# A change to a kernel

A Trainium2 kernel in raw Bass. Each change is traced through the code before it is run; then its result is given, and at the end why.

## The inputs

From the reference program:

~~~python
D_MODEL = 2048
BATCH = 1
SEQ = 256
DEPTH = 1
CTX_LEN = 256
GRID_W = 64
EPS = 1e-6
F32 = jnp.float32
S5_WIDTH = D_MODEL // 2
S5_GROUP = 16
S5_GROUPS = S5_WIDTH // S5_GROUP
S5_STATE = 64
SCAN_CHUNK = 128
LRU_WIDTH = D_MODEL // 2
LRU_HEADS = 16
LRU_BLOCK = LRU_WIDTH // LRU_HEADS
LRU_C = 8.0
CONV_W = 4
CONV_PAD_LO = (CONV_W - 1) // 2
CONV_PAD_HI = CONV_W - 1 - CONV_PAD_LO
N_KEYS = 128
N_EXPERTS = N_KEYS * N_KEYS
PEER_HEADS = 8
PEER_TOPK = 16
PEER_DKEY = 256
PEER_HALF = PEER_DKEY // 2
TOKEN_BLOCK = 128
IN_WIDTH = S5_WIDTH + 2 * LRU_WIDTH + 2 * D_MODEL
kernel_name = 'hybrid_s5_rglru_peer_dit'
~~~

The reference program's inputs, by name, type and shape:

~~~text
x: float32 [1, 256, 2048]
c: float32 [1, 2048]
ctx: float32 [1, 256, 2048]
c_ctx: float32 [2048]
w_ada: float32 [1, 2048, 12288]
b_ada: float32 [1, 12288]
g_norm1: float32 [1, 2048]
w_in: float32 [1, 2048, 7168]
s5_a_re: float32 [1, 2, 64, 64]
s5_a_im: float32 [1, 2, 64, 64]
s5_log_dt: float32 [1, 2, 64]
s5_b_re: float32 [1, 2, 64, 64, 16]
s5_b_im: float32 [1, 2, 64, 64, 16]
s5_c_re: float32 [1, 2, 64, 16, 64]
s5_c_im: float32 [1, 2, 64, 16, 64]
s5_d: float32 [1, 1024]
s5_w_glu: float32 [1, 1024, 1024]
lru_conv_w: float32 [1, 4, 1024]
lru_conv_b: float32 [1, 1024]
lru_lambda: float32 [1, 2, 1024]
lru_w_r: float32 [1, 2, 16, 64, 64]
lru_b_r: float32 [1, 2, 1024]
lru_w_i: float32 [1, 2, 16, 64, 64]
lru_b_i: float32 [1, 2, 1024]
w_proj_a: float32 [1, 1024, 2048]
w_proj_b: float32 [1, 1024, 2048]
w_out: float32 [1, 2048, 2048]
g_norm2: float32 [1, 2048]
peer_w_query: float32 [1, 2048, 2048]
peer_sub_keys: float32 [1, 2, 128, 128]
peer_u: float32 [1, 16384, 2048]
peer_v: float32 [1, 16384, 2048]
g_final: float32 [2048]
~~~

## The kernel

This version passes the check below. Parts that the changes do not touch are left out, as marked.

~~~python
from contextlib import ExitStack
import numpy as np
import concourse.bass as bass
from concourse import mybir
F32 = mybir.dt.float32
U32 = mybir.dt.uint32
ALU = mybir.AluOpType
ACT = mybir.ActivationFunctionType
AX = mybir.AxisListType
P = 128
D = 2048
T = 256
KD = D // P
W = D // 2
KW = W // P
# ... lines 16 to 20 left out
G, H, N, Q = 64, 16, 64, 8
NC = 2 * T // Q
NL = T // Q
GS = 4
# ... lines 25 to 31 stand in the diff
NV, NDIAG = 5, 6
EARLY_HEADS = 5
# ... lines 34 to 39 left out
def build(nc, t):
    ctx = ExitStack()
    with ctx:
        def sb(name, shape, dt=F32, stack=ctx):
            return stack.enter_context(nc.sbuf_tensor(name, shape, dt))[(slice(None),) * len(shape)]
        def sem(name):
            return ctx.enter_context(nc.semaphore(name))
        gates_dram = nc.dram_tensor("gates_dram", (2 * KD, P, T), F32, kind="Internal").ap()
        mods_dram = nc.dram_tensor("mods_dram", (2, 6 * D), F32, kind="Internal").ap()
        u_dram = nc.dram_tensor("u_dram", (KW, P, Q, NC), F32, kind="Internal").ap()
        y_dram = nc.dram_tensor("y_dram", (Q, H, G, NL), F32, kind="Internal").ap()
# ... lines 51 to 57 stand in the diff
        w_pb = t["w_proj_b"].rearrange("a (k p) n -> a p k n", p=P)[0]
        w_out = t["w_out"].rearrange("a (k p) n -> a p k n", p=P)[0]
        w_q = t["peer_w_query"].rearrange("a (k p) n -> a p k n", p=P)[0]
        acc_full, acc_free = sem("acc_full"), sem("acc_free")
        unit_done, ada_used = sem("unit_done"), sem("ada_used")
        fin_full, fin_used = sem("fin_full"), sem("fin_used")
        out_full, out_used = sem("out_full"), sem("out_used")
# ... lines 65 to 127 stand in the diff
        x = s if signal is None else signal
        count[id(x)] = count.get(id(x), 0) + 1
# ... lines 130 to 137 stand in the diff
        ps = st.enter_context(nc.psum_tensor("ps", [P, 8, 512], F32))[:, :, :]
        crow = sb("crow", [2 * KD, P])
        prow = sb("prow", [88, P])
        mrow = sb("mrow", [48, P])
# ... lines 142 to 152 stand in the diff
        lsm = sb("lsm", [P, 8, 16])
        sp8 = sb("sp8", [P, 16])
        bd = mT[:, 0:KW, :].rearrange("p t (x c) -> p t x c", x=2)
        bd2 = mT[:, KW:KD, :].rearrange("p t (x c) -> p t x c", x=2)
        yl = mT[:, 0:KW, :]
        zu = sb("zu", [P, 2, Q, NC])
        U = nT[:, :, 0:T].rearrange("p k (g c) -> p k g c", g=GS)
# ... lines 160 to 165 stand in the diff
        kzero = sb("kzero", [H, G, H])
        Cc = sb("Cc", [P, 2, G, H])
        Bb = sb("Bb", [P, 2, G, H])
        eb = sb("eb", [P, 2, G, 8])
        ea = sb("ea", [P, 2, G, 8])
        dT = sb("dT", [H, G])
        notfirst = sb("notfirst", [P, NC])
        big = sb("big", [P, 14656])
        xt = [big[:, i * D:(i + 1) * D] for i in range(4)]
# ... lines 175 to 177 left out
        btmp = big[:, 4 * D + 2320:4 * D + 2320 + 2 * G * H].rearrange("p (r g h) -> p r g h", r=2, g=G)
# ... lines 179 to 190 left out
        M = take(2 * 2 * GS * Q * H).rearrange("p (b r g n h) -> p b r g n h", b=2, r=2, g=GS, n=Q)
        Mt = take(GS * Q * H).rearrange("p (g n h) -> p g n h", g=GS, n=Q)
        PB = take(2 * GS * P).rearrange("p (r g s h) -> p r g s h", r=2, g=GS, s=Q)
        PBt = take(GS * P).rearrange("p (g s h) -> p g s h", g=GS, s=Q)
        PT = take(2 * 2 * GS * P).rearrange("p (b r g n) -> p b r g n", b=2, r=2, g=GS)
# ... lines 196 to 212 left out
        id0, id_ready = sem("id0"), sem("id_ready")
        x_in = [sem(f"x_in{i}") for i in range(4)]
        rows_in, s5_in, b_in = sem("rows_in"), sem("s5_in"), sem("b_in")
        bd_zero, bd_in = sem("bd_zero"), sem("bd_in")
        silu_sig, silu_done, tr_setup, cols_done = sem("silu_sig"), sem("silu_done"), sem("tr_setup"), sem("cols_done")
        tr_s5, s5cols = sem("tr_s5"), sem("s5cols")
# ... lines 219 to 230 stand in the diff
            sem("lru_done"))
        u_out, u_in, zu_free = sem("u_out"), sem("u_in"), sem("zu_free")
# ... lines 233 to 238 left out
        s5_setup, ssb_read = sem("s5_setup"), sem("ssb_read")
        k_copied, mi_done, rot_done = sem("k_copied"), sem("mi_done"), sem("rot_done")
        gg_done, yb_done, sg_done, ya_done, sgate_done = (sem("gg_done"), sem("yb_done"), sem("sg_done"),
# ... lines 242 to 252 stand in the diff
                sp.wait_ge(y_full, s - 1)
            kv = kst.rearrange("p g n h -> p g (n h)")
            for i in range(Q):
                sp.dma_start(Tz[i * H:(i + 1) * H, s % 2], kv[0:H, :, (Q - 1 - i) * H:(2 * Q - 1 - i) * H])\
                  .then_inc(t_in[s % 2], 16)
        @block.sync
        def _(sp):
            crow_v = crow[:, :]
            sp.dma_start(crow_v[0:KD], t["c"].rearrange("a (k p) -> (a k) p", p=P)).then_inc(rows_in, 16)
            sp.dma_start(crow_v[KD:2 * KD], t["c_ctx"].rearrange("(k p) -> k p", p=P)).then_inc(rows_in, 16)
            sp.dma_start(prow[0:32], t["lru_conv_w"].rearrange("a w (k p) -> (a w k) p", p=P)).then_inc(rows_in, 16)
            sp.dma_start(prow[32:40], t["lru_conv_b"].rearrange("a (k p) -> (a k) p", p=P)).then_inc(rows_in, 16)
            sp.dma_start(prow[40:56], t["lru_lambda"].rearrange("a d (k p) -> (a d k) p", p=P)).then_inc(rows_in, 16)
            sp.dma_start(prow[56:72], t["lru_b_r"].rearrange("a d (k p) -> (a d k) p", p=P)).then_inc(rows_in, 16)
# ... lines 267 to 278 stand in the diff
            link = stepper(pool, pool_s)
            pool.memset(ident[:], 0.0).then_inc(id0, 1)
            pool.wait_ge(id0, 1)
            pool.affine_select(out=ident[:], in_=ident[:], compare_op=ALU.not_equal, fill=1.0, base=0,
                               pattern=[[-1, P]], channel_multiplier=1).then_inc(id_ready, 1)
# ... lines 284 to 286 left out
            for d in range(2):
                src = t["s5_log_dt"][0, d:d + 1, :].to_broadcast([N, G])
                pool.dma_start(sm[d * N:(d + 1) * N, 0, :], src).then_inc(s5_in, 16)
            pool.dma_start(dnat, t["s5_d"].rearrange("a (g h) -> (a g) h", h=H)).then_inc(s5_in, 16)
            for r, name in enumerate(("s5_c_re", "s5_c_im")):
# ... lines 292 to 317 stand in the diff
                    pool.dma_start(U[s * H:(s + 1) * H, :, g, :], src).then_inc(u_in, 16)
            def build_pb(s):
                g = slice(s * GS, (s + 1) * GS)
                pr, pi = (pP[:, r, g, :].unsqueeze(3).to_broadcast([P, GS, Q, H]) for r in range(2))
# ... lines 322 to 338 left out
            def rotations(s):
# ... lines 340 to 352 left out
                for r in range(2):
                    ins = pool.tensor_tensor(Rt[:, r], notfirst[:].unsqueeze(1).to_broadcast([P, GS, NC]),
                                             sm[:, 11, g].unsqueeze(2).to_broadcast([P, GS, NC]), ALU.mult)
                    if r == 0:
                        link(ins)
                    else:
# ... lines 359 to 364 stand in the diff
            imaginary_product(1)
            for s in range(NSTAGE + 2):
                if 2 <= s < NSTAGE:
# ... lines 368 to 370 left out
                if s >= 2:
                    pool.wait_ge(ysb_done, s - 1)
                    r = s - 2
# ... lines 374 to 388 stand in the diff
                    pool.wait_ge(fin_used, 3 * (c - 1))
                for x in range(2):
                    pool.dma_start(sgate[:, c % 2, x].rearrange("p (k n) -> p k n", k=2),
                                   gates_dram[x * KD + 2 * c:x * KD + 2 * c + 2].rearrange("k p n -> p k n"))\
                        .then_inc(sgate_in[c % 2], 16)
        @block.scalar
        def _(act):
            link = stepper(act, act_s)
            for i in range(4):
                src = (t["ctx"] if i < 2 else t["x"])[0, (i % 2) * P:(i % 2 + 1) * P, :]
                act.dma_start(xt[i], src).then_inc(x_in[i], 16)
            act.wait_ge(rows_in, 16 * 7)
            act.activation(crow_sig, crow[:, :], ACT.Sigmoid).then_inc(silu_sig, 1)
            for i in range(4):
                act.wait_ge(x_in[i], 16)
                act.activation(sqt, xt[i], ACT.Square, accum_out=xss[:, i:i + 1]).then_inc(ss_done, 1)
# ... lines 405 to 408 left out
            act.activation(lsm[:, 1], lsm[:, 0], ACT.Exp, scale=-1.0).then_inc(lexp, 1)
            act.wait_ge(re_done, 1)
            act.activation(sm[:, 6, :], sm[:, 4, :], ACT.Tanh, scale=0.5).then_inc(tanh_done, 1)
            act.wait_ge(th_done, 1)
            act.activation(sm[:, 8, :], sm[:, 7, :], ACT.Sin).then_inc(sin_done, 1)
            act.activation(sm[:, 9, :], sm[:, 7, :], ACT.Sin, scale=0.5).then_inc(sin_done, 1)
            act.wait_ge(ms_done, 1)
            act.activation(xss[:, 4:8], xss[:, 4:8], ACT.Sqrt).then_inc(rstd_done, 1)
# ... lines 417 to 432 stand in the diff
                    act.wait_ge(lru_done, k - 2)
                for n in range(4):
# ... lines 435 to 442 left out
                for d in range(2):
                    act.wait_ge(et_done, 4 * k + d + 1)
                    act.activation(rt[:, b, d, :], rt[:, b, d, :], ACT.Tanh, scale=sp8[:, 8 * d + k:8 * d + k + 1])\
                        .then_inc(et_done, 1)
            def roots(k):
                act.wait_ge(q_ready, k + 1)
# ... lines 449 to 458 stand in the diff
                    act.activation(vraw[:, i % 2, T:2 * T].rearrange("p (w r) -> p w r", r=ROWS),
                                   ps[:, i % 2, T:2 * T].rearrange("p (r w) -> p w r", w=GRID_W), ACT.Copy)\
                        .then_inc(acc_free, 1)
                else:
                    k = i - KW
                    if k >= 2:
                        act.wait_ge(u_out, 16 * (k - 1))
                    act.activation(zu[:, k % 2], ps[:, i % 2, :].rearrange("p (c s) -> p s c", s=Q), ACT.Copy)\
                        .then_inc(acc_free, 1)
                if 1 <= i <= KW:
# ... lines 469 to 474 stand in the diff
                    act.wait_ge(s_full, s - 1)
                act.activation(PT[:, s % 2].rearrange("p r g n -> p r (g n)"), ps[:, 4:6, :], ACT.Copy)\
                    .then_inc(pt_done, 1)
            def evac_kst(s):
# ... lines 479 to 481 left out
                for x in range(2):
                    act.activation(kst[0:H, :, Q * x:Q * x + Q - 1, :],
                                   ps[0:H, 2 + x, 0:GS * (Q - 1) * H].rearrange("p (g n h) -> p g n h", g=GS, h=H),
                                   ACT.Copy).then_inc(k_copied, 1)
# ... lines 486 to 488 left out
            def evac_s(s):
# ... lines 490 to 494 left out
                act.activation(o_[0:N], v[0:N], ACT.Copy).then_inc(ssb_done, 1)
                for h_ in range(2):
                    c = slice(h_ * NL, (h_ + 1) * NL)
                    act.activation(o_[N:P, :, c], v[N:P, :, c][:, :, ::-1], ACT.Copy).then_inc(ssb_done, 1)
# ... lines 499 to 503 left out
                    .then_inc(ysb_done, 1)
            for k in range(KW):
# ... lines 506 to 532 stand in the diff
                for g in range(8):
                    act.dma_start(z5[g * H:(g + 1) * H, k], y_dram[:, :, k * 8 + g, :].rearrange("s h c -> h s c"))\
                        .then_inc(z5_in, 16)
            for s in range(NSTAGE + 2):
# ... lines 537 to 541 left out
                if s >= 2:
                    evac_y(s - 2)
# ... lines 544 to 555 stand in the diff
                act.wait_ge(acc_full, L0 + k + 1)
                if k >= 2:
                    act.wait_ge(ya_done, k - 1)
                act.activation(sg[:, k % 2], ps[:, k % 2, 0:T], ACT.Sigmoid).then_inc(acc_free, 1)
        @block.vector
        def _(v):
# ... lines 562 to 565 left out
            def step(ins):
                link_base[0] += 1
                ins.then_inc(dve, 1)
# ... lines 569 to 579 stand in the diff
            v.tensor_copy(scol[:, :, 0:2], ps[:, 2, 0:32].rearrange("p (j k) -> p k j", j=2)).then_inc(cols_done, 1)
            step(v.tensor_copy(pcol[:], ps[:, 2, 32:120]))
            step(v.tensor_copy(bcol[:], ps[:, 2, 128:176]))
# ... lines 583 to 604 left out
            s_ = lambda i: sm[:, i, :]
# ... lines 606 to 623 left out
            EM, R1, CM, CS, XR, XI, CR, CI, DEN = 10, 11, 12, 13, 14, 15, 16, 17, 18
# ... lines 625 to 646 left out
            def cmul(o_re, o_im, ar, ai, br, bi, t1, t2):
                step(tt(t1, ai, bi, ALU.mult))
                step(tt(t2, ar, bi, ALU.mult))
                step(tt(o_re, ar, br, ALU.mult))
# ... lines 651 to 667 stand in the diff
                step(v.tensor_copy(dst[:, 0, :, 1], base_re))
                step(v.tensor_copy(dst[:, 1, :, 1], base_im))
                for j in range(2, n):
                    cmul(dst[:, 0, :, j], dst[:, 1, :, j], dst[:, 0, :, j - 1], dst[:, 1, :, j - 1], base_re, base_im,
# ... lines 672 to 687 left out
            for i in range(3):
# ... lines 689 to 712 stand in the diff
                step(v.tensor_copy(pwq[N:P, r], pw[N:P, r, :, 1:Q + 1][:, :, ::-1]))
                step(v.tensor_copy(pP[0:N, r], pw[0:N, r, :, 0:Q][:, :, ::-1]))
                step(v.tensor_copy(pP[N:P, r], pw[N:P, r, :, 0:Q]))
            def conv(k):
                v.wait_ge(acc_free, V0 + k + 1)
                if k >= 4:
                    v.wait_ge(g_full, 4 * (k - 3))
                src, dst = vraw[:, k % 2], xc[:, k % 4]
# ... lines 721 to 723 left out
                for j in (0, 2, 3):
                    lo, hi = max(0, 1 - j), max(0, j - 1)
# ... lines 726 to 740 left out
            def scans(k):
# ... lines 742 to 751 left out
                tt(yl[:, k], rt[:, b, 0, T:2 * T], rt[:, b, 1, T:2 * T], ALU.add).then_inc(lru_done, 1)
                v.wait_ge(lru_done, k + 1)
            for i in range(KW + 3):
                if i < KW:
                    conv(i)
                if 2 <= i <= KW + 1:
# ... lines 758 to 763 stand in the diff
                c_r, c_i = (Cc[:, r, g, :].unsqueeze(2).to_broadcast([P, GS, Q, H]) for r in range(2))
# ... lines 765 to 771 left out
                tt(M[:, b, 1], M[:, b, 1], Mt, ALU.subtract).then_inc(m_done, 1)
# ... lines 773 to 828 left out
        def _(pe):
            pe.wait_ge(id_ready, 1)
            pe.wait_ge(silu_done, 1)
            pe.transpose(ps[:, 2, 0:32], crow[:], ident[0:32, 0:32]).then_inc(tr_setup, 1)
            pe.transpose(ps[:, 2, 32:120], prow[:], ident[0:88, 0:88]).then_inc(tr_setup, 1)
            pe.wait_ge(mrow_in, 16 * 2)
            pe.transpose(ps[:, 2, 128:176], mrow[:], ident[0:48, 0:48]).then_inc(tr_setup, 1)
# ... lines 836 to 838 left out
            pe.transpose(ps[0:H, 3, 2 * G:3 * G], dnat, ident[0:G, 0:G]).then_inc(tr_s5, 1)
            for r in range(2):
                for k in range(KW):
# ... lines 842 to 879 stand in the diff
                pe.wait_ge(s5_setup, 4)
                for g in range(G):
                    for r in range(2):
                        last = pe.matmul(ps[0:H, 4 + g // 32, (g % 32) * H:(g % 32 + 1) * H], Bb[:, r, g, :],
# ... lines 884 to 922 stand in the diff
            def s5_params(s):
# ... lines 924 to 930 left out
                for g in range(GS):
                    for r in range(2):
                        for x, part in ((1, slice(0, N)), (0, slice(N, P))):
                            last = pe.matmul(ps[0:H, 2 + x, g * nk:(g + 1) * nk], Bb[part, r, s * GS + g, :],
# ... lines 935 to 941 left out
                for r in range(2):
                    for g in range(GS):
                        last = pe.transpose(ps[:, 4 + r, g * P:(g + 1) * P], PB[:, r, g].rearrange("p s h -> p (s h)"),
                                            ident[:])
                last.then_inc(x_full, 1)
            def s5_states(s):
# ... lines 948 to 951 left out
                for r in range(2):
                    for g in range(GS):
                        last = pe.matmul(ps[:, 6, (r * GS + g) * NC:(r * GS + g + 1) * NC], PT[:, s % 2, r, g, :],
                                         U[:, s, g, :], start=True, stop=True)
                last.then_inc(s_full, 1)
            def s5_out(s):
# ... lines 958 to 963 left out
                for g in range(GS):
                    pe.matmul(out[g], Tz[:, b, g, :], U[:, s, g, NL:2 * NL], start=(g == 0), stop=False,
                              skip_group_check=True)
                    for r in range(2):
                        last = pe.matmul(out[g], M[:, b, r, g].rearrange("p n h -> p (n h)"), Hs[:, b, r, g, :],
                                         start=False, stop=(g == GS - 1 and r == 1), skip_group_check=True)
# ... lines 970 to 996 stand in the diff
                    for k in range(KW):
                        last = pe.matmul(ps[:, a % 2, 0:T], w[:, k, j * P:(j + 1) * P],
                                         z5[:, k].rearrange("p s c -> p (s c)"), start=(k == 0), stop=(k == KW - 1))
                    last.then_inc(acc_full, 1)
            pe.wait_ge(acc_free, L0 + KW)
            pe.wait_ge(ysb_done, NSTAGE)
            for c in range(D // COLS):
                if c >= 3:
                    pe.wait_ge(fin_used, 3 * (c - 2))
                if c == 0:
# ... lines 1007 to 1014 stand in the diff
                                             y[:, k], start=(k == 0), stop=(k == KW - 1))
                    last.then_inc(fin_full, 1)
def peer(nc, t, sem, w_ring, ident, mT, units, load_unit, unit, unit_done, out_full, out_used, q_full, q_used,
         mods_dram):
    first = len(units) - 2 * 2 * (D // COLS)
# ... lines 1020 to 1022 left out
    with ExitStack() as st:
        def sb(name, shape, dt=F32):
            return st.enter_context(nc.sbuf_tensor(name, shape, dt))[(slice(None),) * len(shape)]
        ps = st.enter_context(nc.psum_tensor("ps2", [P, 8, 512], F32))[:, :, :]
# ... lines 1027 to 1030 left out
        rows = sb("rows", [P, 4, D])
# ... lines 1032 to 1080 left out
        def _(sp):
# ... lines 1082 to 1094 left out
        def _(pool):
# ... lines 1096 to 1123 left out
        def _(act):
# ... lines 1125 to 1183 left out
        def _(v):
            n = [0]
            def step(ins):
                n[0] += 1
                ins.then_inc(dve3, 1)
                v.wait_ge(dve3, n[0])
# ... lines 1190 to 1257 left out
            def add_experts(i):
                v.wait_ge(v_used, (i + 1) * HEADS * K)
                acc = ps[:, 4 * i:4 * i + 4, :].rearrange("p c n -> p (c n)")
# ... lines 1261 to 1387 left out
~~~

## The check

Each version is built for the chip and then run in the instruction-level simulator with its race detector on. The run must end, and the outputs must be finite and agree with the reference within bounds. A version can fail by a data race, a semaphore race, a deadlock, NaN or inf, wrong values, a read of memory that it has not written, or a refusal by the build. The simulator fills memory that was never written with NaN and refuses most reads of bytes that still belong to an earlier tile. The race detector takes semaphore waits and drains, with what follows from them, as order. Queue order serves between TensorE's matmuls and transposes, except in the row-tile case below; on another engine it does not order a compute instruction's write after an earlier compute instruction's read, whatever the distance. It also counts as data races, when nothing orders them, two engines on one PSUM bank and 32-partition quadrant, reads included; two matmuls from different row tiles of one tiling mode into one bank and quadrant; and two Pool instructions in which different Q7 cores both read or both write the same 16 partitions, the cores being counted from each operand's start partition. A wait on an engine's compute instruction covers its earlier compute instructions. Most reads of SBUF or PSUM bytes last written under another tensor's name are refused, padding included.

## Change 1, to the kernel above

~~~diff
--- before.py
+++ after.py
@@ -25,7 +25,8 @@
 NSTAGE = G // GS
 NLAG = 2 * Q - 1
 COLS = 256
-ADA = 512
+FIRST_CHUNKS = (1, 0)
+LATE_CHUNKS = (2, 3, 4, 5)
 UK = 8
 RING = 5
 NKEYS, HEADS, TOPK = 128, 8, 16
@@ -51,7 +52,6 @@
         w_ring = sb("w_ring", [P, RING, UK, COLS])
         ident = sb("ident", [P, P])
         mT = sb("mT", [P, KD, T])
-        w_ada = t["w_ada"].rearrange("a (k p) n -> a p k n", p=P)[0]
         w_in = t["w_in"].rearrange("a (k p) n -> a p k n", p=P)[0]
         w_glu = t["s5_w_glu"].rearrange("a (k p) n -> a p k n", p=P)[0]
         w_pa = t["w_proj_a"].rearrange("a (k p) n -> a p k n", p=P)[0]
@@ -65,63 +65,79 @@
         q_full, q_used = sem("q_full"), sem("q_used")
         w_in_sem = [sem(f"w_landed{i}") for i in range(RING)]
         units = []
-        n_done = [0]
-        def plan_pair(w, c, s, count):
-            n_done[0] += 1
-            units.append((w[:, 0:UK, c * COLS:(c + 1) * COLS], unit_done, n_done[0]))
-            units.append((w[:, UK:KD, c * COLS:(c + 1) * COLS], s, count))
-        acc = 0
-        n_ada = [0]
-        def plan_ada(q, count):
-            for x in range(4):
-                src = w_ada[:, 4 * x:4 * x + 4, q * ADA:(q + 1) * ADA]
-                if x < 3:
-                    n_ada[0] += 1
-                    units.append((src, ada_used, n_ada[0]))
-                else:
-                    units.append((src, acc_full, count))
-        for q in range(8):
-            acc += 1
-            plan_ada(q, acc)
-        for first in (W // COLS, 0):
-            for c in range(W // COLS):
-                acc += 2
-                plan_pair(w_in, first + c, acc_full, acc)
+        freed_by, uses = [None] * RING, [0] * RING
+        def plan(src, slot, freed):
+            uses[slot] += 1
+            units.append((src, slot, freed_by[slot], uses[slot]))
+            freed_by[slot] = freed
+            return len(units) - 1
+        n_pairs, n_ada = [0], [0]
+        def plan_ada(chunk, k, slot):
+            n_ada[0] += 1
+            return plan(t["w_ada"][0, k * P:(k + 1) * P, chunk * D:(chunk + 1) * D], slot, (ada_used, n_ada[0]))
+        def first_half(w, c, slot):
+            n_pairs[0] += 1
+            return plan(w[:, 0:UK, c * COLS:(c + 1) * COLS], slot, (unit_done, n_pairs[0]))
+        def second_half(w, c, slot, s, count):
+            return plan(w[:, UK:KD, c * COLS:(c + 1) * COLS], slot, (s, count))
+        ada_at = [plan_ada(c, k, (KD * i + k) % RING) for i, c in enumerate(FIRST_CHUNKS) for k in range(KD)]
+        late = [(c, k) for c in LATE_CHUNKS for k in range(KD)]
+        wide = [W // COLS + c for c in range(W // COLS)] + list(range(W // COLS))
+        after_wide = [2 * W // COLS + c for c in range(W // COLS)] + [3 * W // COLS + s for s in range(NSTAGE)]
+        pairs = wide + after_wide
+        turn = (2, 0, 1)
+        pair_at = [[0, 0] for _ in pairs]
+        def plan_first(n, slot):
+            pair_at[n][0] = first_half(w_in, pairs[n], slot)
+        def plan_second(n, slot):
+            pair_at[n][1] = second_half(w_in, pairs[n], slot, acc_full, 2 * n + 2)
+        plan_first(0, turn[0])
+        plan_second(0, turn[1])
+        ada_at += [plan_ada(*late[x], 3 + x) for x in range(2)]
+        for n in range(len(wide)):
+            plan_first(n + 1, turn[(2 * n + 2) % 3])
+            ada_at += [plan_ada(*late[8 * n + x], 3 + x % 2) for x in range(2, 8)]
+            plan_second(n + 1, turn[(2 * n + 3) % 3])
+            if n + 1 < len(wide):
+                ada_at += [plan_ada(*late[8 * n + 8 + x], 3 + x) for x in range(2)]
+        n_slot = [2]
+        def next_slot():
+            n_slot[0] = (n_slot[0] + 1) % RING
+            return (n_slot[0] + RING - 1) % RING
+        for n in range(len(wide) + 1, len(pairs)):
+            plan_first(n, next_slot())
+            plan_second(n, next_slot())
+        glu_at = []
+        acc = 2 * len(pairs)
         for c in range(W // COLS):
             acc += 2
-            plan_pair(w_in, 2 * W // COLS + c, acc_full, acc)
-        for s in range(NSTAGE):
-            acc += 2
-            plan_pair(w_in, 3 * W // COLS + s, acc_full, acc)
-            acc += 2
-            plan_ada(8 + s, acc - 1)
-        for c in range(W // COLS):
-            acc += 2
-            units.append((w_glu[:, :, c * COLS:(c + 1) * COLS], acc_full, acc))
+            glu_at.append(plan(w_glu[:, :, c * COLS:(c + 1) * COLS], next_slot(), (acc_full, acc)))
         NFIN = D // COLS
+        fin_at = []
         for c in range(NFIN):
-            units.append((w_pa[:, :, c * COLS:(c + 1) * COLS], fin_full, 2 * c + 1))
-            units.append((w_pb[:, :, c * COLS:(c + 1) * COLS], fin_full, 2 * c + 2))
-        for c in range(NFIN):
-            plan_pair(w_out, c, out_full, c + 1)
-        for c in range(NFIN):
-            plan_pair(w_q, c, q_full, c + 1)
+            for x, w in enumerate((w_pa, w_pb)):
+                fin_at.append(plan(w[:, :, c * COLS:(c + 1) * COLS], next_slot(), (fin_full, 2 * c + 1 + x)))
+        for w, s in ((w_out, out_full), (w_q, q_full)):
+            for c in range(NFIN):
+                first_half(w, c, next_slot())
+                second_half(w, c, next_slot(), s, c + 1)
         def load_unit(eng, u):
-            if u >= RING:
-                eng.wait_ge(units[u - RING][1], units[u - RING][2])
-            slot = w_ring[:, u % RING]
-            if units[u][0].shape[1] == 4:
-                slot = ada_view(slot)
-            eng.dma_start(slot, units[u][0]).then_inc(w_in_sem[u % RING], 16)
+            src, slot, freed, _ = units[u]
+            if freed is not None:
+                eng.wait_ge(freed[0], freed[1])
+            dst = w_ring[:, slot]
+            if len(src.shape) == 2:
+                dst = row_view(dst)
+            eng.dma_start(dst, src).then_inc(w_in_sem[slot], 16)
         def unit(pe, u):
-            pe.wait_ge(w_in_sem[u % RING], 16 * (u // RING + 1))
-            return w_ring[:, u % RING]
-        mixer(nc, t, ctx, sem, w_ring, ident, mT, units, load_unit, unit, acc_full, acc_free, unit_done,
-              ada_used, fin_full, fin_used, mods_dram, u_dram, y_dram, gates_dram)
+            pe.wait_ge(w_in_sem[units[u][1]], 16 * units[u][3])
+            return w_ring[:, units[u][1]]
+        mixer(nc, t, ctx, sem, w_ring, ident, mT, units, load_unit, unit, (ada_at, pair_at, glu_at, fin_at),
+              acc_full, acc_free, unit_done, ada_used, fin_full, fin_used, mods_dram, u_dram, y_dram, gates_dram)
         peer(nc, t, sem, w_ring, ident, mT, units, load_unit, unit, unit_done,
              out_full, out_used, q_full, q_used, mods_dram)
-def ada_view(slot):
-    return slot.rearrange("p k n -> p (k n)").rearrange("p (k n) -> p k n", n=ADA)
+def row_view(slot):
+    return slot.rearrange("p k n -> p (k n)")
 def stepper(eng, s):
     count = {}
     def link(ins, signal=None):
@@ -130,8 +146,9 @@
         ins.then_inc(x, 1)
         eng.wait_ge(x, count[id(x)])
     return link
-def mixer(nc, t, ctx, sem, w_ring, ident, mT, units, load_unit, unit, acc_full, acc_free, unit_done,
+def mixer(nc, t, ctx, sem, w_ring, ident, mT, units, load_unit, unit, places, acc_full, acc_free, unit_done,
           ada_used, fin_full, fin_used, mods_dram, u_dram, y_dram, gates_dram):
+    ada_at, pair_at, glu_at, fin_at = places
     with ExitStack() as st:
         def sb(name, shape, dt=F32):
             return st.enter_context(nc.sbuf_tensor(name, shape, dt))[(slice(None),) * len(shape)]
@@ -142,11 +159,9 @@
         scol = sb("scol", [P, KD, 32])
         pcol = sb("pcol", [P, 88])
         bcol = sb("bcol", [P, 48])
-        mcol = sb("mcol", [P, 2, KD, 2])
-        sel = sb("sel", [P, 2])
+        mcol = sb("mcol", [P, 2, 4, 4, 2])
         nscale = sb("nscale", [P, 2, KD])
         nshift = sb("nshift", [P, 2, KD])
-        modst = sb("modst", [1, 2, ADA])
         crow_sig = sb("crow_sig", [2 * KD, P])
         nT = sb("nT", [P, KD, 2 * T])
         xss = sb("xss", [P, 8])
@@ -160,6 +175,7 @@
         sqt = nT.rearrange("p k n -> p (k n)")[:, 0:D]
         part = zu.rearrange("p b s c -> p b (s c)")
         gst = sb("gst", [P, 2, 2, T])
+        mod_rows = gst.rearrange("p b x n -> p b (x n)")
         sm = sb("sm", [P, 20, G])
         pP = sb("pP", [P, 2, G, Q])
         pwq = sb("pwq", [P, 2, G, Q])
@@ -219,12 +235,13 @@
         ss_done, ms_done, rstd_done, xn_done = sem("ss_done"), sem("ms_done"), sem("rstd_done"), sem("xn_done")
         dt_done, re_done, tanh_done, th_done, sin_done = (sem("dt_done"), sem("re_done"), sem("tanh_done"),
                                                            sem("th_done"), sem("sin_done"))
-        sel_ready, sel_done = sem("sel_ready"), sem("sel_done")
+        mod_free, sel_done, nt_raw = sem("mod_free"), sem("sel_done"), sem("nt_raw")
         bb_ready, kz_full, kz_done = sem("bb_ready"), sem("kz_full"), sem("kz_done")
         gst_out, sgate_in = [sem("gst_out0"), sem("gst_out1")], [sem("sgate_in0"), sem("sgate_in1")]
         gt_done = sem("gt_done")
         labs, lexp, sp_done = sem("labs"), sem("lexp"), sem("sp_done")
-        mods_out, mrow_in, mcol_tr, norm_ready = sem("mods_out"), sem("mrow_in"), sem("mcol_tr"), sem("norm_ready")
+        mods_out = [sem("mods_out0"), sem("mods_out1")]
+        mrow_in, norm_ready, scol_zero = sem("mrow_in"), sem("norm_ready"), sem("scol_zero")
         nt_tr, nt_ctx, nt_lat = sem("nt_tr"), sem("nt_ctx"), sem("nt_lat")
         conv_done, g_full, g_sig, et_done, q_ready, sq_done, lru_done = (
             sem("conv_done"), sem("g_full"), sem("g_sig"), sem("et_done"), sem("q_ready"), sem("sq_done"),
@@ -242,11 +259,12 @@
                                                           sem("ya_done"), sem("sgate_done"))
         dve, act_s, pool_s = sem("dve_step"), sem("act_step"), sem("pool_step")
         block = st.enter_context(nc.Block())
-        A0, V0, U0, G0 = 0, 8, 16, 24
+        V0, U0, G0 = 0, 8, 16
         S0 = G0 + KW
-        L0 = S0 + 4 * NSTAGE
-        STAGE_UNITS = 4 * 8 + 2 * (8 + 4)
-        NUNITS_HERE = STAGE_UNITS + 6 * NSTAGE + 4 + 2 * (D // COLS)
+        L0 = S0 + 2 * NSTAGE
+        STAGE_UNITS = pair_at[S0 // 2][0]
+        NUNITS_HERE = fin_at[-1] + 1
+        NFIRST, NLATE = len(FIRST_CHUNKS), len(LATE_CHUNKS)
         def toeplitz(sp, s):
             sp.wait_ge(k_copied, 3 * s + 3)
             if s >= 2:
@@ -267,12 +285,10 @@
             sp.dma_start(prow[72:88], t["lru_b_i"].rearrange("a d (k p) -> (a d k) p", p=P)).then_inc(rows_in, 16)
             sp.dma_start(mrow[0:32], t["b_ada"][0, 0:2 * D].rearrange("(k p) -> k p", p=P)).then_inc(mrow_in, 16)
             sp.dma_start(mrow[32:48], t["g_norm1"].rearrange("a (k p) -> (a k) p", p=P)).then_inc(mrow_in, 16)
-            for u in range(len(units)):
-                if u == NUNITS_HERE + RING:
-                    break
-                s, x = divmod(u - STAGE_UNITS, 6)
-                if x == 5 and 1 <= s <= NSTAGE:
-                    toeplitz(sp, s - 1)
+            for u in range(NUNITS_HERE + RING):
+                s, x = divmod(u - STAGE_UNITS, 2)
+                if x == 1 and 3 <= s < NSTAGE + 3:
+                    toeplitz(sp, s - 3)
                 load_unit(sp, u)
         @block.gpsimd
         def _(pool):
@@ -292,26 +308,32 @@
                 for d in range(2):
                     pool.dma_start(cnat[:, r, :, d * N:(d + 1) * N],
                                    t[name][0, d].rearrange("(k g) h n -> (g h) k n", g=8)).then_inc(s5_in, 16)
-            for r, name in enumerate(("s5_b_re", "s5_b_im")):
-                for d in range(2):
-                    pool.dma_start(Bb[d * N:(d + 1) * N, r], t[name][0, d].rearrange("g n h -> n g h"))\
-                        .then_inc(b_in, 16)
             pool.memset(mT[:], 0.0).then_inc(bd_zero, 1)
             pool.wait_ge(bd_zero, 1)
+            pool.wait_ge(ada_used, NFIRST * KD - 6)
             for d, dst in enumerate((bd, bd2)):
                 for x, name in enumerate(("lru_w_r", "lru_w_i")):
                     src = t[name][0, d].rearrange("(k e) i j -> e i k j", e=2)
                     for e in range(2):
                         pool.dma_start(dst[e * 64:(e + 1) * 64, :, x, e * 64:(e + 1) * 64], src[e])\
                             .then_inc(bd_in, 16)
-            def store_mods(s):
-                pool.wait_ge(acc_free, S0 + 4 * s + 4)
-                pool.dma_start(mods_dram[0:1, (8 + s) * ADA:(9 + s) * ADA], modst[0:1, s % 2]).then_inc(mods_out, 16)
-                pool.wait_ge(mods_out, 16 * (s + 1))
+            for r, name in enumerate(("s5_b_re", "s5_b_im")):
+                for d in range(2):
+                    pool.dma_start(Bb[d * N:(d + 1) * N, r], t[name][0, d].rearrange("g n h -> n g h"))\
+                        .then_inc(b_in, 16)
+            def store_mods(q):
+                pool.wait_ge(mod_free, NFIRST + q + 1)
+                rows = mod_rows[0:P:32, q % 2]
+                at = LATE_CHUNKS[q] * D
+                pool.dma_start(mods_dram[0, at:at + D].rearrange("(j n) -> j n", j=4), rows).then_inc(mods_out[q % 2], 16)
+            store_mods(0)
             for k in range(KW):
+                if k % 4 == 0:
+                    store_mods(1 + k // 4)
                 pool.wait_ge(acc_free, U0 + k + 1)
                 pool.dma_start(u_dram[k], zu[:, k % 2]).then_inc(u_out, 16)
                 pool.wait_ge(u_out, 16 * (k + 1))
+            store_mods(3)
             for s in range(Q):
                 for g in range(GS):
                     src = u_dram[:, :, s, :].rearrange("k (a b h) c -> b h (k a) c", h=H, b=GS)[g]
@@ -359,6 +381,7 @@
                         ins.then_inc(rot_done, 1)
                         pool.wait_ge(rot_done, s + 1)
             pool.wait_ge(s5_setup, 4)
+            pool.wait_ge(bb_ready, 2)
             pool.wait_ge(lru_done, KW)
             build_pb(0)
             imaginary_product(0)
@@ -374,15 +397,14 @@
                     pool.dma_start(y_dram[:, :, r * GS:(r + 1) * GS, :].rearrange("s h g c -> (s h) g c"),
                                    ysb[:, r % 2]).then_inc(y_out[r % 2], 16)
                 if s < NSTAGE:
-                    pool.wait_ge(acc_free, S0 + 4 * s + 2)
+                    pool.wait_ge(acc_free, S0 + 2 * s + 2)
                     pool.dma_start(gates_dram[2 * s:2 * s + 2].rearrange("k p n -> p k n"), gst[:, s % 2])\
                         .then_inc(gst_out[s % 2], 16)
-                if 1 <= s <= NSTAGE:
-                    store_mods(s - 1)
                 if s + 1 < NSTAGE:
                     build_pb(s + 1)
             for i in range(2):
                 pool.wait_ge(gst_out[i], 16 * NSTAGE // 2)
+                pool.wait_ge(mods_out[i], 16 * NLATE // 2)
             pool.wait_ge(acc_free, L0)
             for c in range(D // COLS):
                 if c >= 2:
@@ -417,16 +439,24 @@
             act.wait_ge(rstd_done, 1)
             for i in range(4):
                 act.activation(xt[i], xt[i], ACT.Copy, scale=xss[:, 4 + i:5 + i]).then_inc(xn_done, 1)
-            for q in range(8):
-                act.wait_ge(acc_full, A0 + q + 1)
-                if q >= 2:
-                    act.wait_ge(sel_done, q - 1)
-                act.activation(part[:, q % 2], ps[:, (A0 + q) % 2, :], ACT.Copy).then_inc(acc_free, 1)
-            act.wait_ge(norm_ready, 1)
+            def first_rows(q):
+                act.wait_ge(ada_used, KD * (q + 1))
+                act.activation(part[:, q], ps[:, q, :], ACT.Copy).then_inc(mod_free, 1)
+            first_rows(0)
             for k in range(KD):
                 act.wait_ge(nt_tr, k + 1)
-                act.activation(nT[:, k, 0:T], ps[:, 2 + k % 2, 0:T], ACT.Identity, scale=nscale[:, 1, k:k + 1],
+                act.activation(nT[:, k, :], ps[:, 2 + k % 4, :], ACT.Copy).then_inc(nt_raw, 1)
+            first_rows(1)
+            act.wait_ge(norm_ready, 1)
+            act.wait_ge(nt_raw, KD)
+            for k in range(KD):
+                act.activation(nT[:, k, 0:T], nT[:, k, 0:T], ACT.Identity, scale=nscale[:, 1, k:k + 1],
                                bias=nshift[:, 1, k:k + 1]).then_inc(nt_ctx, 1)
+            def late_rows(q):
+                act.wait_ge(ada_used, KD * (NFIRST + q + 1))
+                if q >= 2:
+                    act.wait_ge(mods_out[q % 2], 16 * (q // 2))
+                act.activation(mod_rows[:, q % 2], ps[:, 6 + q % 2, :], ACT.Copy).then_inc(mod_free, 1)
             def gates(k):
                 b = k % 3
                 if k >= 3:
@@ -449,10 +479,10 @@
                 for d in range(2):
                     act.activation(rt[:, k % 3, d, :], rt[:, k % 3, d, :], ACT.Sqrt).then_inc(sq_done, 1)
             for i in range(2 * KW):
+                if i and i % 4 == 0:
+                    late_rows(i // 4 - 1)
                 act.wait_ge(acc_full, V0 + i + 1)
                 if i < KW:
-                    if i == 0:
-                        act.wait_ge(nt_tr, KD)
                     if i >= 2:
                         act.wait_ge(conv_done, i - 1)
                     link(act.activation(vraw[:, i % 2, 0:T], ps[:, i % 2, 0:T], ACT.Copy))
@@ -469,6 +499,7 @@
                     gates(i - 1)
                 if 2 <= i <= KW + 1:
                     roots(i - 2)
+            late_rows(NLATE - 1)
             def evac_pt(s):
                 act.wait_ge(x_full, s + 1)
                 if s >= 2:
@@ -506,27 +537,17 @@
                 act.wait_ge(acc_full, G0 + k + 1)
                 if k >= 2:
                     act.wait_ge(yb_done, k - 1)
+                else:
+                    act.wait_ge(mods_out[k], 16 * NLATE // 2)
                 act.activation(gst[:, k % 2, 0], ps[:, k % 2, 0:T], ACT.Gelu_apprx_tanh).then_inc(acc_free, 1)
             def gate(s, j):
-                a = S0 + 4 * s + j
+                a = S0 + 2 * s + j
                 act.wait_ge(acc_full, a + 1)
                 if s == 0:
                     act.wait_ge(yb_done, KW)
                 if s >= 2:
                     act.wait_ge(gst_out[s % 2], 16 * (s // 2))
                 act.activation(gst[:, s % 2, j], ps[:, a % 2, 0:T], ACT.Sigmoid).then_inc(acc_free, 1)
-            def mod_parts(s):
-                a = S0 + 4 * s + 2
-                act.wait_ge(acc_full, a + 1)
-                if s == 0:
-                    act.wait_ge(u_out, 16 * KW)
-                act.activation(part[:, s % 2], ps[:, a % 2, :], ACT.Copy).then_inc(acc_free, 1)
-            def mod_sums(s):
-                a = S0 + 4 * s + 3
-                act.wait_ge(acc_full, a + 1)
-                if s >= 2:
-                    act.wait_ge(mods_out, 16 * (s - 1))
-                act.activation(modst[0:1, s % 2], ps[0:1, a % 2, :], ACT.Copy).then_inc(acc_free, 1)
             def load_z5(k):
                 for i in range(2):
                     act.wait_ge(y_out[i], 16 * (k + 1))
@@ -544,12 +565,8 @@
                 if s < NSTAGE:
                     evac_kst(s)
                     evac_pt(s)
-                if s < NSTAGE:
-                    mod_parts(s)
                 if 1 <= s <= NSTAGE:
                     evac_s(s - 1)
-                if s < NSTAGE:
-                    mod_sums(s)
             load_z5(KW - 1)
             act.wait_ge(h_done, NSTAGE * 4)
             for k in range(KW):
@@ -569,11 +586,8 @@
                 v.wait_ge(dve, link_base[0])
             tt, tsc, stt = v.tensor_tensor, v.tensor_scalar, v.scalar_tensor_tensor
             step(v.memset(notfirst[:, 0:1], 0.0))
-            v.memset(scol[:], 0.0).then_inc(sel_ready, 1)
-            v.wait_ge(id_ready, 1)
-            v.tensor_reduce(sel[:], ident.rearrange("p (g c) -> p c g", g=4)[:, 0:2, :], AX.X, ALU.add)\
-                .then_inc(sel_ready, 1)
-            v.wait_ge(sel_ready, 2)
+            v.memset(scol[:], 0.0).then_inc(scol_zero, 1)
+            v.wait_ge(scol_zero, 1)
             v.wait_ge(silu_sig, 1)
             tt(crow[:], crow[:], crow_sig, ALU.mult).then_inc(silu_done, 1)
             v.wait_ge(tr_setup, 3)
@@ -651,17 +665,6 @@
                 step(tt(o_im, ai, br, ALU.mult))
                 step(tt(o_re, o_re, t1, ALU.subtract))
                 step(tt(o_im, o_im, t2, ALU.add))
-            v.wait_ge(b_in, 16 * 4)
-            cr, ci = (s_(x).unsqueeze(2).to_broadcast([P, G, H]) for x in (CR, CI))
-            step(tt(btmp[:, 0], ci, Bb[:, 1], ALU.mult))
-            step(tt(btmp[:, 1], ci, Bb[:, 0], ALU.mult))
-            step(tt(Bb[:, 0], cr, Bb[:, 0], ALU.mult))
-            step(tt(Bb[:, 1], cr, Bb[:, 1], ALU.mult))
-            tt(Bb[:, 0], Bb[:, 0], btmp[:, 0], ALU.subtract).then_inc(bb_ready, 1)
-            tt(Bb[:, 1], Bb[:, 1], btmp[:, 1], ALU.add).then_inc(bb_ready, 1)
-            step(tt(kzero[:], ident[0:H, 0:H].unsqueeze(1).to_broadcast([H, G, H]),
-                    dT[:].unsqueeze(2).to_broadcast([H, G, H]), ALU.mult))
-            v.wait_ge(bb_ready, 2)
             def chain(dst, n, base_re, base_im):
                 step(v.memset(dst[:, 0, :, 0:1], 1.0))
                 step(v.memset(dst[:, 1, :, 0:1], 0.0))
@@ -689,24 +692,21 @@
                 square(nr, ni, er, ei)
                 er, ei, nr, ni = nr, ni, er, ei
             chain(ea, 8, er, ei)
-            for b in range(2):
-                v.wait_ge(kz_full, b + 1)
-                kz = kzero[:, b * 32:(b + 1) * 32, :].rearrange("p g h -> p (g h)")
-                tt(kz, kz, ps[0:H, 4 + b, :], ALU.add).then_inc(kz_done, 1)
-            v.wait_ge(kz_done, 2)
-            v.wait_ge(sel_done, 8)
-            step(v.tensor_copy(mcol.rearrange("p m k r -> p (m k r)"), ps[:, 7, 0:4 * KD]))
+            by_rows = lambda x: x.rearrange("p (j i) -> p i j", i=4)
+            v.wait_ge(sel_done, 1)
+            step(v.tensor_copy(mcol[:, 0].rearrange("p i j r -> p (i j r)"), ps[:, 7, 0:2 * KD]))
             for x in range(2):
-                step(tt(nshift[:, x], mcol[:, 0, :, x], bcol[:, 0:16], ALU.add))
-                step(tt(nscale[:, x], mcol[:, 1, :, x], bcol[:, 16:32], ALU.add))
+                step(tt(by_rows(nscale[:, x]), mcol[:, 0, :, :, x], by_rows(bcol[:, 16:32]), ALU.add))
                 step(tsc(nscale[:, x], nscale[:, x], 1.0, None, ALU.add))
-                if x == 0:
-                    step(tt(nscale[:, x], nscale[:, x], bcol[:, 32:48], ALU.mult))
-                else:
-                    tt(nscale[:, x], nscale[:, x], bcol[:, 32:48], ALU.mult).then_inc(norm_ready, 1)
+                step(tt(nscale[:, x], nscale[:, x], bcol[:, 32:48], ALU.mult))
+            v.wait_ge(sel_done, 2)
+            step(v.tensor_copy(mcol[:, 1].rearrange("p i j r -> p (i j r)"), ps[:, 7, 2 * KD:4 * KD]))
+            step(tt(by_rows(nshift[:, 0]), mcol[:, 1, :, :, 0], by_rows(bcol[:, 0:16]), ALU.add))
+            tt(by_rows(nshift[:, 1]), mcol[:, 1, :, :, 1], by_rows(bcol[:, 0:16]), ALU.add).then_inc(norm_ready, 1)
+            v.wait_ge(norm_ready, 1)
+            v.wait_ge(nt_raw, KD)
             for k in range(KD):
-                v.wait_ge(nt_tr, k + 1)
-                tsc(nT[:, k, T:2 * T], ps[:, 4 + k % 2, 0:T], nscale[:, 0, k:k + 1], nshift[:, 0, k:k + 1],
+                tsc(nT[:, k, T:2 * T], nT[:, k, T:2 * T], nscale[:, 0, k:k + 1], nshift[:, 0, k:k + 1],
                     ALU.mult, ALU.add).then_inc(nt_lat, 1)
             for r in range(2):
                 step(v.tensor_copy(pwq[0:N, r], pw[0:N, r, :, 1:Q + 1]))
@@ -758,6 +758,22 @@
                     q_of(i - 2)
                 if i >= 3:
                     scans(i - 3)
+            v.wait_ge(b_in, 16 * 4)
+            cr, ci = (s_(x).unsqueeze(2).to_broadcast([P, G, H]) for x in (CR, CI))
+            step(tt(btmp[:, 0], ci, Bb[:, 1], ALU.mult))
+            step(tt(btmp[:, 1], ci, Bb[:, 0], ALU.mult))
+            step(tt(Bb[:, 0], cr, Bb[:, 0], ALU.mult))
+            step(tt(Bb[:, 1], cr, Bb[:, 1], ALU.mult))
+            tt(Bb[:, 0], Bb[:, 0], btmp[:, 0], ALU.subtract).then_inc(bb_ready, 1)
+            tt(Bb[:, 1], Bb[:, 1], btmp[:, 1], ALU.add).then_inc(bb_ready, 1)
+            step(tt(kzero[:], ident[0:H, 0:H].unsqueeze(1).to_broadcast([H, G, H]),
+                    dT[:].unsqueeze(2).to_broadcast([H, G, H]), ALU.mult))
+            v.wait_ge(bb_ready, 2)
+            for b in range(2):
+                v.wait_ge(kz_full, b + 1)
+                kz = kzero[:, b * 32:(b + 1) * 32, :].rearrange("p g h -> p (g h)")
+                tt(kz, kz, ps[0:H, 4 + b, :], ALU.add).then_inc(kz_done, 1)
+            v.wait_ge(kz_done, 2)
             def build_m(s):
                 b, g = s % 2, slice(s * GS, (s + 1) * GS)
                 pr, pi = (pwq[:, r, g, :].unsqueeze(3).to_broadcast([P, GS, Q, H]) for r in range(2))
@@ -842,38 +858,47 @@
                     last = pe.transpose(ps[:, 4 + 2 * r + k // 4, (k % 4) * P:(k % 4 + 1) * P], cnat[:, r, k], ident[:])
             last.then_inc(tr_s5, 1)
             pe.wait_ge(cols_done, 1)
-            n = [0]
             def free(a):
                 if a >= 2:
                     pe.wait_ge(acc_free, a - 1)
-            def mods(a):
-                free(a)
-                for x in range(4):
-                    w = ada_view(unit(pe, n[0]))
-                    n[0] += 1
-                    for j in range(4):
-                        last = pe.matmul(ps[32 * j:32 * j + 32, a % 2, :], scol[:, 4 * x + j, :], w[:, j, :],
-                                         start=(x == 0), stop=(x == 3))
-                    last.then_inc(ada_used if x < 3 else acc_full, 1)
+            ada_n = [0]
+            def ada_unit(bank):
+                k = ada_n[0] % KD
+                w = row_view(unit(pe, ada_at[ada_n[0]]))
+                ada_n[0] += 1
+                for j in range(4):
+                    last = pe.matmul(ps[32 * j:32 * j + 32, bank, :], scol[:, k, :], w[:, j * 512:(j + 1) * 512],
+                                     start=(k == 0), stop=(k == KD - 1))
+                last.then_inc(ada_used, 1)
+            def late_units():
+                q, k = divmod(ada_n[0] - NFIRST * KD, KD)
+                if k == 0 and q >= 2:
+                    pe.wait_ge(mod_free, NFIRST + q - 1)
+                ada_unit(6 + q % 2)
             def mod_columns(q):
-                pe.wait_ge(acc_free, A0 + q + 1)
-                if q == 0:
-                    pe.wait_ge(s5_setup, 4)
+                pe.wait_ge(mod_free, q + 1)
                 for i in range(4):
-                    c = 2 * (4 * q + i)
-                    last = pe.matmul(ps[:, 7, c:c + 2], part[:, q % 2, i * P:(i + 1) * P], sel[:], start=True, stop=True)
+                    c = 2 * KD * q + 8 * i
+                    last = pe.matmul(ps[:, 7, c:c + 8].rearrange("p (j r) -> p j r", j=4),
+                                     part[:, q, i * P:(i + 1) * P],
+                                     ident.rearrange("p (j c) -> p j c", j=4)[:, :, 0:2], start=True, stop=True)
                 last.then_inc(sel_done, 1)
-            def columns(a, lo, hi):
-                w = [unit(pe, n[0]), unit(pe, n[0] + 1)]
-                n[0] += 2
+            def columns(a, lo, hi, beside=None):
+                w = [unit(pe, u) for u in pair_at[a // 2]]
                 for j in range(2):
                     free(a + j)
                     for k in range(KD):
+                        if a + j == 0:
+                            pe.wait_ge(nt_ctx, k + 1)
+                            pe.wait_ge(nt_lat, k + 1)
                         last = pe.matmul(ps[:, (a + j) % 2, 0:hi - lo], w[k // UK][:, k % UK, j * P:(j + 1) * P],
                                          nT[:, k, lo:hi], start=(k == 0), stop=(k == KD - 1))
                         if j == 1 and k == UK - 1:
                             last.then_inc(unit_done, 1)
-                    last.then_inc(acc_full, 1)
+                        elif k == KD - 1:
+                            last.then_inc(acc_full, 1)
+                        if beside is not None and k % 4 == 3:
+                            beside()
                     yield
             def lag_zero():
                 pe.wait_ge(bb_ready, 2)
@@ -884,39 +909,36 @@
                                          Cc[:, r, g, :], start=(r == 0), stop=(r == 1))
                     if g % 32 == 31:
                         last.then_inc(kz_full, 1)
-            for q in range(8):
-                mods(A0 + q)
-                if q == 5:
-                    lag_zero()
-                if q >= 1:
-                    mod_columns(q - 1)
-            mod_columns(7)
+            for k in range(KD):
+                ada_unit(0)
             pe.wait_ge(xn_done, 4)
-            pe.wait_ge(norm_ready, 1)
-            pe.wait_ge(kz_done, 2)
+            pe.wait_ge(s5_setup, 4)
             for k in range(KD):
-                if k >= 2:
-                    pe.wait_ge(nt_ctx, k - 1)
-                    pe.wait_ge(nt_lat, k - 1)
+                if k >= 4:
+                    pe.wait_ge(nt_raw, k - 3)
                 for i in range(4):
-                    last = pe.transpose(ps[:, 2 + 2 * (i // 2) + k % 2, (i % 2) * P:(i % 2 + 1) * P], xt[i][:, k * P:(k + 1) * P], ident[:])
+                    last = pe.transpose(ps[:, 2 + k % 4, i * P:(i + 1) * P], xt[i][:, k * P:(k + 1) * P], ident[:])
                 last.then_inc(nt_tr, 1)
-            pe.wait_ge(nt_ctx, KD)
-            pe.wait_ge(nt_lat, KD)
-            pe.wait_ge(bd_in, 16 * 8)
+            mod_columns(0)
+            for k in range(KD):
+                ada_unit(1)
+            mod_columns(1)
             def gates(k):
                 pe.wait_ge(conv_done, k + 1)
                 if k >= 1:
                     pe.wait_ge(g_sig, 4 * k)
+                else:
+                    pe.wait_ge(bd_in, 16 * 8)
                 for i in range(4):
                     pe.matmul(ps[:, 2 + i, :], (bd, bd2)[i // 2][:, k, i % 2, :], xc[:, k % 4], start=True, stop=True)\
                         .then_inc(g_full, 1)
             i = 0
             for c in range(2 * KW // 2):
-                for _ in columns(V0 + 2 * c, 0, 2 * T):
+                for _ in columns(V0 + 2 * c, 0, 2 * T, late_units):
                     if 1 <= i <= KW:
                         gates(i - 1)
                     i += 1
+            lag_zero()
             for c in range(KW // 2):
                 for _ in columns(G0 + 2 * c, T, 2 * T):
                     pass
@@ -970,27 +992,19 @@
                 last.then_inc(y_full, 1)
             for s in range(NSTAGE + 2):
                 if s < NSTAGE:
-                    two = columns(S0 + 4 * s, T, 2 * T)
+                    two = columns(S0 + 2 * s, T, 2 * T)
                     next(two)
                     if s >= 2:
                         s5_out(s - 2)
                     next(two)
                     s5_params(s)
-                    mods(S0 + 4 * s + 2)
                 else:
                     s5_out(s - 2)
                 if 1 <= s <= NSTAGE:
                     s5_states(s - 1)
-                if s < NSTAGE:
-                    a = S0 + 4 * s + 3
-                    free(a)
-                    pe.wait_ge(acc_free, a)
-                    pe.matmul(ps[0:1, a % 2, :], sel[:, 0:1], part[:, s % 2], start=True, stop=True)\
-                        .then_inc(acc_full, 1)
             pe.wait_ge(z5_in, 16 * 8 * KW)
             for c in range(KW // 2):
-                w = unit(pe, n[0])
-                n[0] += 1
+                w = unit(pe, glu_at[c])
                 for j in range(2):
                     a = L0 + 2 * c + j
                     free(a)
@@ -1007,8 +1021,7 @@
                     pe.wait_ge(ya_done, KW)
                     pe.wait_ge(yb_done, KW + 1)
                 for x, y in enumerate((ya, yb)):
-                    w = unit(pe, n[0])
-                    n[0] += 1
+                    w = unit(pe, fin_at[2 * c + x])
                     for j in range(2):
                         for k in range(KW):
                             last = pe.matmul(ps[:, 2 + 2 * (c % 3) + x, j * T:(j + 1) * T], w[:, k, j * P:(j + 1) * P],
~~~

### Trace

1. The hunks, in order.
- Constants: `ADA` gives way to `FIRST_CHUNKS` and `LATE_CHUNKS`.
- Planner: each unit now carries a slot, a free condition and a use count. `row_view` replaces `ada_view`.
- Tensors: `mcol` is reshaped, `sel` and `modst` go, and `mod_rows` is a view of `gst`.
- Semaphores: `mod_free`, `nt_raw`, `scol_zero` and a pair `mods_out` appear.
- SP: toeplitz is placed at `x == 1`.
- Pool: the `Bb` loads move later, `store_mods` is new, and a `bb_ready` wait is added.
- Act: `first_rows`, raw `nT` copies, in-place modulation and `late_rows`.
- Vector: the `Bb` and `kzero` work moves after the LRU loop, and `mcol` is read from bank 7 in two parts.
- PE: `ada_unit`, `late_units`, a new `mod_columns`, four-bank transposes, and `lag_zero` moved.

2. Ring slots. The first 32 ada units use slots u % 5, so units 27 to 31 sit in slots 2, 3, 4, 0, 1. Pair 0 takes slots 2 and 0, waiting `ada_used` 28 and 31. late 0 and 1 take slots 3 and 4 (29 and 30). Pair 1's first half takes slot 1 (32), and late 2 takes slot 3 (33). Pair 1's second half takes slot 2, waiting `unit_done` 1, which pair 0 gives at j=1, k=7. Could SP block before late 7, which PE needs at j=1, k=15? late 7 waits for late 5, issued at k=7, and its load precedes pair 1's second half. Middle trip: pair 2's first half takes slot 0 at `acc_full` 2. Last trip: n=7 plans late 58 to 63, with pair 8 in slots 0 and 1. `next_slot` then returns 2, 3, 4, and so on, and pair 9's first half waits for pair 7's second half, `acc_full` 16. No cycle appears.

3. Counts. There are 28 pairs, so `acc` is 56, which equals L0 = 24 + 32. `late_units` runs 16 columns × 4 = 64 times, matching 4 × 16 late units. In `columns`, j=1 gives `unit_done` at k=7 and `acc_full` at k=15. The counts agree.

4. Toeplitz. `toeplitz(s - 3)` precedes the second-half load of stage s. PE iteration 2 needs Tz of stage 0, issued before relative unit 7. Unit 6 waits for unit 1, which is stage 0's second half and already consumed. For toeplitz(15), s=18: units 35 and 36 wait for units 30 and 31, both consumed in stage 15. This is free of deadlock.

5. Values of the first modulation. The ada matmuls put condition r and column j*512+n at partition 32j+r, column n. `mod_columns` multiplies `part[:, q, i*P:(i+1)*P]` by identity columns 32j+r, which gives entry (i, j, r) for k = 4j+i. `by_rows` maps index 4j+i to (i, j). Chunk 1 comes first and feeds `nscale`, and chunk 0 feeds `nshift`. All are right. The output is 8 columns at c = 32q + 8i, so q=0 fills bank 7 columns 0 to 31 and q=1 fills columns 32 to 63.

6. Bank 7 between those two calls. Vector now does `v.wait_ge(sel_done, 1)` and then `v.tensor_copy(mcol[:, 0]..., ps[:, 7, 0:2 * KD])`. PE does `mod_columns(0)`, sixteen `ada_unit(1)`, then `mod_columns(1)`, which writes `ps[:, 7, c:c + 8]` from c=32. Columns are disjoint, but the bank and all four quadrants are shared. Is the read finished before that write?

7. Waits on PE between the two calls: each `unit` waits on `w_in_sem`, and `mod_columns(1)` waits `mod_free` 2. The DMA loads wait only on `ada_used` for these units (and `freed` None at first), which PE itself raises. `mod_free` 2 comes from `first_rows(1)` on ScalarE, which waits `ada_used` 32. Before it ScalarE ran the raw copies, waiting `nt_tr`, also from PE. None of these is signalled by Vector after the `mcol[:, 0]` copy. PE's `xn_done` and `s5_setup` waits precede `mod_columns(0)`, so they cannot follow a copy that itself waits for `sel_done` 1.

8. Does Vector's later work close it? `norm_ready` comes after both copies, but PE meets its consequence only through `nt_ctx` and `nt_lat` in the first `columns`, after `mod_columns(1)`. The removed code waited `sel_done` 8 before its one copy, so no PE column write remained to run beside it. In the new code the read and the second write have no path between them. The Trainium skill's PSUM page says that a TensorE write and a VectorE read of one bank and quadrant collide even on disjoint columns. This is a fault in the ordering itself, whatever the usual timing of sixteen unit loads.

9. Second read of bank 7 and the late groups. The `mcol[:, 1]` copy follows `sel_done` 2 and precedes `norm_ready`. Late q=1 writes bank 7 only after PE passed `nt_ctx`, hence after `norm_ready`. That later reuse is ordered.

10. Other moved reads. `part` is read by PE before the first wide column, and ScalarE overwrites `zu` only after `acc_full` 9. `lag_zero` reuses banks 4 and 5 after `bb_ready` 2, which follows all scans on Vector and so the gate sigmoids. The dropped `kz_done` wait is covered when G columns from the fifth on need `acc_free` past a gelu that waited `yb_done`. The Vector code for `yb` lies in left-out lines that follow the kz adds.

11. `late_rows` and `store_mods`. q=0 is evacuated at i=4 and q=1 at i=8. q=2, at i=12, waits `mods_out[0]` 16, which `store_mods(0)` gives. Pool stores q=2 before U tile 4, whose evacuation also comes at i=12, after `late_rows(2)`. q=3 follows the loop, and gelu waits `mods_out[k]` 32 before reusing `gst`. Neither a stall nor an early overwrite shows.

12. Weighing. Slots, counts, column order and late stores hold. The reuse of banks 2 and 3 rests partly on left-out setup lines. The printed lines leave one pair unordered: Vector's copy of `ps[:, 7, 0:32]` and PE's `mod_columns(1)` in the same bank. A detector that between two engines accepts only semaphore waits and drains, with what follows from them, as order should report that pair as a PSUM bank conflict before any value is compared. The forecast is a data race.

Verdict before the run: it fails with a data race (chance of passing: 6 in 100).

### Result

The version failed with a data race.

~~~text
PsumBankConflict: PSUM bank conflict (core 0): PE WRITE(ps) and the earlier DVE READ(ps) both use PSUM bank 7, partitions 0-31, and nothing orders them: the earlier instruction is DVE instruction #225 and engine PE is only synchronized with DVE instructions through #49.
Prior Instruction I-2497 : DVE TensorCopy wait:S[sel_done]>=1 out=[dt.float32@mcol_set:[[64, 128], [1, 32]]] in=[dt.float32@ps_set+3584:[[4096, 128], [1, 32]]]  update:S[dve_step]++1
Current Instruction I-3805 :  PE Matmult wait:S[mod_free]>=2 out=[dt.float32@ps_set+3616:[[4096, 128], [1, 8]]] in=[dt.float32@ident_set:[[128, 128], [32, 4], [1, 2]], dt.float32@zu_set+512:[[1024, 128], [1, 128]]] start_tensor_calc=True stop_tensor_calc=True tile_size=(128, 128) tile_position=(0, 0) 
~~~

## Trying a fix

Steps 6 to 8 found this fault. Vector's #225 is the `mcol[:, 0]` copy of `ps[:, 7, 0:32]` after `sel_done` 1. The PE matmul waiting `mod_free` 2 is `mod_columns(1)` at column 32, and PE knows Vector only through #49. Taking both copies after `sel_done` 2 leaves no later column write beside them.

~~~diff
--- before.py
+++ after.py
@@ -694,5 +694,5 @@
             chain(ea, 8, er, ei)
             by_rows = lambda x: x.rearrange("p (j i) -> p i j", i=4)
-            v.wait_ge(sel_done, 1)
+            v.wait_ge(sel_done, 2)
             step(v.tensor_copy(mcol[:, 0].rearrange("p i j r -> p (i j r)"), ps[:, 7, 0:2 * KD]))
             for x in range(2):
@@ -700,5 +700,4 @@
                 step(tsc(nscale[:, x], nscale[:, x], 1.0, None, ALU.add))
                 step(tt(nscale[:, x], nscale[:, x], bcol[:, 32:48], ALU.mult))
-            v.wait_ge(sel_done, 2)
             step(v.tensor_copy(mcol[:, 1].rearrange("p i j r -> p (i j r)"), ps[:, 7, 2 * KD:4 * KD]))
             step(tt(by_rows(nshift[:, 0]), mcol[:, 1, :, :, 0], by_rows(bcol[:, 0:16]), ALU.add))
~~~

Both bank 7 reads now follow both calls of `mod_columns`, and the next PE write there, late group 1, follows `norm_ready` through `nt_lat`. PE and ScalarE need nothing from Vector between the two counts, so the later wait closes no cycle. The remaining risk is a hidden second fault: `btmp` now lives later among the views of `big`, whose layout is left out, and the reuse of banks 4 and 5 after the kz adds rests partly on left-out lines. Chance of passing: 77 in 100.

The patched version passed the check.

The pass confirms that taking both copies after `sel_done` 2 orders the pair in bank 7; the patched version was not run on a chip. The patch cures the fault. It gives up Vector's `mcol[:, 0]` copy and the `nscale` steps running beside `ada_unit(1)`. The second hunk removes a wait that the first made redundant. The doubts about `btmp` and banks 4 and 5 were marked as resting on left-out lines, and the check reported nothing there.

## Why change 1 failed

The deciding rule, in the message and in the Trainium skill's PSUM page, is that two engines must be ordered by bank and quadrant, not by address. Before the change one copy came after `sel_done` 8, when every column write was done, and PE waited for `norm_ready` before going on.

By that page an overlap on a chip raises `PSUM_COLLISION` and corrupts reads. Sixteen weight loads stand between the two PE calls, but Vector may reach its copy late, and nothing forbids an overlap; this was not run on a chip.

The trace in hindsight. The forecast was right. Steps 6 to 8 decided it, and they hold: they named the pair that the message reports. One remark in step 1 is false: it calls `store_mods` new, but the diff removes an earlier `store_mods(s)` and rewrites it as `store_mods(q)`. Nothing in the forecast rests on this. Step 10 leaned on left-out lines for `yb`, and step 12 left the reuse of banks 2 and 3 partly on left-out setup lines. The patched version leaves the slots, counts, late stores and those reuses untouched, so its pass settles these doubts for the check.

To carry over. When one evacuation of a PSUM bank is split into two, with matmuls between them, check that the first read and each matmul between them that writes a quadrant of that bank which the read covers are ordered, even when the columns are disjoint: the matmul must wait for the read, or the read for the matmul, as in the patch.
